# A change to a kernel

A Trainium2 kernel in raw Bass. Each change is traced through the code before it is run; then its result is given, and at the end why.

## The inputs

From the reference program:

~~~python
D_MODEL = 1024
BATCH = 1
SEQ = 256
DEPTH = 2
HEAD_DIM = 64
N_HEAD_SLOTS = D_MODEL // HEAD_DIM
MIX_WIDTH = N_HEAD_SLOTS * HEAD_DIM
HEADS_PER_MIXER = N_HEAD_SLOTS // 2
KV_HEADS = 2
GROUP = HEADS_PER_MIXER // KV_HEADS
HQ = HEADS_PER_MIXER * HEAD_DIM
KVW = KV_HEADS * HEAD_DIM
Q_BLOCK = 128
NSA_CMP_LEN = 32
NSA_CMP_STRIDE = 16
NSA_SEL_LEN = 64
NSA_SEL_TOP = 8
NSA_WINDOW = 512
NSA_FORCE = 1e4
SWA_WINDOW = 128
MOBA_BLOCK = 256
MOBA_TOP = 3
MOBA_Q_CHUNK = 32
REL_BUCKETS = 32
REL_MAX_DIST = 128
D_FF = ((8 * D_MODEL // 3 + 255) // 256) * 256
RMS_EPS = 1e-6
NEG = -1e30
AB_WIDTH = HQ + 6 * KVW + 3 * HEADS_PER_MIXER + HQ + 2 * KVW
CD_WIDTH = HQ + 2 * KVW + 3 * HQ
N_EVEN = (DEPTH + 1) // 2
N_ODD = DEPTH // 2
DEPTH_2 = 1
MIX_WIDTH_2 = D_MODEL
ATTN_WIDTH = MIX_WIDTH_2 // 2
N_Q_HEADS = ATTN_WIDTH // HEAD_DIM
N_KV_HEADS = 2
KV_WIDTH = N_KV_HEADS * HEAD_DIM
TOK_WIDTH = MIX_WIDTH_2 - ATTN_WIDTH
N_TOK_HEADS = TOK_WIDTH // HEAD_DIM
CHUNK = 128
def setup_inputs(seed=0):
    out = dict(first_inputs(seed))
    for name, value in second_inputs(seed + 1).items():
        if name != "x":
            out[name + "_2"] = value
    return out
def setup_inputs(seed=0):
    import zlib
    import numpy as np
    out = dict(_drawn_inputs(seed))
    spreads = {}
    factors = {'swa_sinks': 8.0,
     'b_ada_2': 5.744,
     'g_norm1_2': 5.083,
     'g_q_2': 8.0,
     'g_k_2': 8.0,
     'g_tok_v_2': 8.0,
     'b_s_2': 8.0,
     'g_attn_out_2': 7.397,
     'g_tok_out_2': 7.247,
     'g_norm2_2': 5.274,
     'b_conv_2': 8.0}
    for name, (base, spread) in spreads.items():
        noise = np.random.default_rng([zlib.crc32(name.encode()), seed]).standard_normal(out[name].shape)
        drawn = base * np.exp(spread * noise) if base else spread * noise
        out[name] = __import__('jax').numpy.asarray(drawn.astype(out[name].dtype))
    for name, factor in factors.items():
        out[name] = (out[name] * factor).astype(out[name].dtype)
    return out
~~~

## The kernel

This version passes the check below. Parts that the changes do not touch are left out, as marked.

~~~python
import math
from contextlib import ExitStack
import numpy as np
import concourse.bass as bass
from concourse import mybir
F32 = mybir.dt.float32
F32R = mybir.dt.float32r
ALU = mybir.AluOpType
ACT = mybir.ActivationFunctionType
AX = mybir.AxisListType.X
P = 128
D = 1024
KT = D // P
# ... lines 14 to 29 left out
AB_UNITS, CD_UNITS, SB_UNITS = 24, 26, 22
FFN_UNITS = 3 * FT
BASE = {}
_p = 0
for _name, _n in (("ab", AB_UNITS), ("f0", FFN_UNITS), ("cd", CD_UNITS), ("f1", FFN_UNITS),
                  ("sb", SB_UNITS), ("f2", FFN_UNITS)):
    BASE[_name] = _p
# ... lines 37 to 127 left out
def build_program(nc, A):
    with ExitStack() as ctx:
        def sb(name, shape, dt=F32):
# ... lines 131 to 182 left out
        bank = [ctx.enter_context(nc.psum_tensor(f"bank{i}", [P, 512], F32)) for i in range(8)]
# ... lines 184 to 220 left out
        misc_taken = sem("misc_taken")
# ... lines 222 to 285 left out
        eps_ready = sem("eps_ready")
        dve_done = sem("dve_done")
        act_done = sem("act_done")
        qk_sq = sem("qk_sq")
        qk_ms = sem("qk_ms")
        qk_rstd = sem("qk_rstd")
        qk_ln = sem("qk_ln")
        tables_ready = sem("tables_ready")
        tok_mixed = sem("tok_mixed")
        qk_rot = sem("qk_rot")
        qk_done = sem("qk_done")
        tokv_ms = sem("tokv_ms")
        tokv_rstd = sem("tokv_rstd")
        tokv_ready = sem("tokv_ready")
        tok_psum = sem("tok_psum")
        tok_ready = sem("tok_ready")
        tokms = sem("tokms")
        tokrstd = sem("tokrstd")
        an_in = sem("an_in")
        an_out = sem("an_out")
        mixf_ready = sem("mixf_ready")
        mixH_ready = sem("mixH_ready")
        out_ready = sem("out_ready")
        out_stored = sem("out_stored")
# ... lines 310 to 322 stand in the diff
        SCALED0 = {"cd": 0, "sb": 18}
        NUNITS = {"cd": CD_UNITS, "sb": SB_UNITS}
        AB_PROJ = [0, 1, 2, 6, 7, 8, 9, 10, 11, 12, 13, 14, 15]
        AB_TILE = [0, 1, 2, 3, 5, 6, 7, 8, 4, 9, 10, 11, 12]
        AB_NUMBER = {e: n for n, e in enumerate(AB_PROJ)}
        AB_STEPS = 15
        AB_FILL = [[8], [9], [10], [], [11], [12], [13], [14], [15], [16], [17], [18], [19, 20], [21, 22], [23]]
        def ab_split(s):
            return min(29, max(e for fill in AB_FILL[:s + 1] for e in fill) + 5)
        def ab_jobs(s):
            return min(JOBS_END["ab"], JOBS_END["start"] + (24 * (s + 1) + 13) // 14)
        def ab_heads(s):
            t, tiles = (s // 2, ((5, 2, 0), (5, 3, 1))[s % 2]) if s < 8 else (s - 8, (9, 4, 2))
            return t, tiles[0] + t, tiles[1], tiles[2]
        def ab_head(b):
            s = b // 2
            return ab_heads(s)[0] + 4 * (b % 2)
        AB_FT_STEP = [5, 6, 7, 9, 10, 11, 12, 13]
        Y_BANK = {"ab": 2}
        def ab_o_bank(f):
            return bank[6 + f % 2] if f < 4 else bank[7]
        def ab_score_bank(b):
            return bank[b % 2]
        def ab_turn_bank(b):
# ... lines 347 to 357 left out
        VALUES = {"cd": {e: e - 13 for e in range(13, 18)}, "sb": {0: 5, 1: 6, 2: 7, 3: 8, 10: 9}}
# ... lines 359 to 363 left out
        def unit_tile(phase, e):
            if e in VALUES[phase]:
                return sq[:, VALUES[phase][e] % 2, 0:S]
            return proj[:, e if phase == "cd" else SB_TILE[e], :]
# ... lines 368 to 397 left out
        TILE0 = {"f0": 0, "f1": FT, "f2": 2 * FT}
        START_JOBS = [(0, k, n * D) for n in (1, 0) for k in range(KT)]
        ON_TENSOR = (2, 9, 11, 13)
        ON_VECTOR = [q for q in range(2 * KT) if q not in ON_TENSOR]
        JOBS = [START_JOBS[q] + (acc0, START_JOBS[q][2]) for q in ON_VECTOR]
        JOBS_END = {"start": len(JOBS)}
        JOBS += [(1, k, n * D, acc0, n * D) for k in range(KT) for n in range(2)]
        JOBS_END["modA1"] = len(JOBS)
        JOBS += [(0, k, 2 * D, acc0, 2 * D) for k in range(KT)]
        JOBS_END["ab"] = len(JOBS)
        late_acc = strips[:, 6:8, :, :].rearrange("p a s j -> p (a s j)")
        def ffn_jobs(m):
            return ([(m + d, k, n * D, *((acc1, (n + 1) * D) if d == 1 else (acc0, n * D)))
                     for k in range(KT) for d in (1, 2) for n in range(2)]
                    + [(m, k, 2 * D, acc1, 0) for k in range(KT)])
        JOBS += ffn_jobs(1)
        JOBS_END["f0"] = len(JOBS)
        JOBS += [(2, k, 2 * D, acc0, 2 * D) for k in range(KT)]
        JOBS_END["cd"] = len(JOBS)
        JOBS += [(5, k, 2 * D, late_acc, 0) for k in range(KT)]
        JOBS_END["late"] = len(JOBS)
        JOBS += ffn_jobs(3)
        JOBS_END["f1"] = len(JOBS)
        JOBS += [(4, k, 2 * D, acc0, 2 * D) for k in range(KT)]
        JOBS_END["sb"] = len(JOBS)
        def cd_jobs(e):
# ... lines 424 to 431 stand in the diff
                return 0
            return 2 if t < 16 else TAIL_JOBS[t]
        def mod_column(m, j):
            if j >= 16:
                a, at = (acc1, 0) if m in (1, 3) else ((late_acc, 0) if m == 5 else (acc0, 2 * D))
                j -= 16
            else:
                a, at = (acc1, D) if m in (2, 4) else (acc0, 0)
            return a[:, at + j * P:at + (j + 1) * P]
        strips_flat = strips[:, :, :, :].rearrange("p a s j -> p (a s j)")
        spare_job = strips[:, 4:6, :, :].rearrange("p a s j -> p (a s j)")
        third = [acc1[:, n * D:(n + 1) * D] for n in range(3)]
        start_slots = [raw[:, 4, :], raw[:, 5, :], otok[:, 0, :], sn[:, :, :].rearrange("p a b -> p (a b)"),
                       pr[:, :, :].rearrange("p a b -> p (a b)"), otok[:, 1, :], modbuf[:, 0, :], modbuf[:, 1, :],
                       modbuf[:, 2, :], acc0[:, 2 * D:3 * D],
                       vt[:, :, :, :].rearrange("p q a b -> p (q a b)")[:, 0:D], third[0], third[1],
                       sn[:, :, :].rearrange("p a b -> p (a b)"),
                       strips_flat[:, 2 * D:3 * D], strips_flat[:, 3 * D:4 * D]]
        def job_value(d):
            if d < JOBS_END["ab"]:
                return 16 * ((d - JOBS_END["start"]) // 2 + 1)
            return 16 * ((d - JOBS_END["ab"]) // 4 + 1)
        def job_buffer(d):
            if d < JOBS_END["start"]:
                q = ON_VECTOR[d]
                return start_slots[q], start_full[q], 16
            if d < JOBS_END["ab"]:
                return modbuf[:, d % 2, :], mod_full[d % 2], job_value(d)
            n = (d - JOBS_END["ab"]) % 4
# ... lines 461 to 467 left out
        Y_UNIT = {"cd": BASE["cd"] + 18, "sb": BASE["sb"] + 14}
        FIDX = {"ab": 0, "f0": 1, "f1": 2, "f2": 3}
        def wait_y(eng, phase, b):
            if phase in Y_UNIT:
                wait_unit(eng, Y_UNIT[phase] + (2 * b + 1 if phase == "cd" else 4 + b))
            elif b < 3:
                eng.wait_ge(y_ready, 3 * FIDX[phase] + b + 1)
            else:
                wait_unit(eng, 23 if phase == "ab" else BASE[phase] + 3 * FT - 1)
# ... lines 477 to 495 left out
        def _(sp):
# ... lines 497 to 509 left out
            def load_job(d):
                m, k, col, _, _ = JOBS[d]
                if d >= JOBS_END["ab"] + 4:
                    sp.wait_ge(mod_used, d - 3)
                elif JOBS_END["start"] + 2 <= d < JOBS_END["ab"] + 2:
# ... lines 515 to 522 left out
            class Cursor:
                job = JOBS_END["start"]
            def jobs_upto(n):
                while Cursor.job < n:
                    load_job(Cursor.job)
                    Cursor.job += 1
# ... lines 529 to 555 left out
            jobs_upto(JOBS_END["start"] + 2)
            for p in range(12, 14):
                load_unit(p)
            for s in range(AB_STEPS):
                if s == 1:
                    sp.wait_ge(misc_psum, misc["cmpk"] + 1)
# ... lines 562 to 567 left out
                jobs_upto(ab_jobs(s))
            def ffn(phase, m):
                base = BASE[phase]
                d0 = JOBS_END["sb"] if phase == "f2" else JOBS_END[phase] - 5 * KT
                def step(t, i=None):
# ... lines 573 to 575 left out
                    if i is None:
                        if u < FT:
                            jobs_upto(Cursor.job + jobs_of(phase, u))
# ... lines 579 to 588 left out
                jobs_upto(Cursor.job + jobs_of(phase, 0))
# ... lines 590 to 599 left out
            for e in range(2, CD_UNITS):
                load_unit(BASE["cd"] + e + RING)
                jobs_upto(cd_jobs(e))
            ffn("f1", 3)
            for e in range(2, SB_UNITS):
                load_unit(BASE["sb"] + e + RING)
                jobs_upto(JOBS_END["f1"] + min(KT, 2 * e // 3))
# ... lines 607 to 614 left out
        def _(pool):
# ... lines 616 to 618 left out
            pool.wait_ge(misc_taken, misc["mod0h"] + 1)
# ... lines 620 to 624 left out
        def _(act):
# ... lines 626 to 643 left out
            def split_upto(n):
                while hi.at < min(n, N_UNITS):
                    split_high(hi.at)
                    hi.at += 1
# ... lines 648 to 659 left out
            def norm_a(a):
# ... lines 661 to 664 left out
                if a == 0:
                    split_upto(2)
                    for k in range(KT):
                        act.wait_ge(hf_ready, k + 1)
                        if k == 0:
                            act.wait_ge(misc_taken, misc["mod0h"] + 1)
                        nc.scalar.activation(hH[:, k, 0:S], tt[:, k, :], ACT.Identity,
                                             bias=mv[:, 0, k:k + 1]).then_inc(hH_ready, 1)
            def shift_high(a):
                act.wait_ge(misc_taken, misc[SHIFT_OF[a]] + 1)
# ... lines 675 to 677 left out
            def raw_high(a, k):
                act.wait_ge(x_ready, KT * (a - 1) + k + 1)
                nc.scalar.activation(hH[:, k, 0:S], x[:, k, :], ACT.Copy, scale=sc1[:, a, k:k + 1]).then_inc(hH_ready, 1)
            def raw_square(a, b):
                nc.scalar.activation(squares_buffer(1, b), xfl[:, b * 512:(b + 1) * 512],
                                     ACT.Square).then_inc(sq_ready, 1)
            def raw_a(a, base):
                n = NORMS.index(f"A{a}")
                shift_high(a)
                act.wait_ge(sq_used, 4 * n)
                for b in range(4):
                    raw_high(a, 2 * b)
                    raw_high(a, 2 * b + 1)
                    raw_square(a, b)
                split_upto(base + RING)
                norm_rstd(n)
            def norm_b(i, phase):
                n = NORMS.index(f"B{i}")
                squares(n, lambda b: wait_y(act, phase, b), lambda b: bank[Y_BANK.get(phase, 0) + b][:, :])
                norm_rstd(n)
            def take_proj(phase, e, dst, scale=1.0, func=ACT.Copy):
                wait_unit(act, BASE[phase] + e)
                nc.scalar.activation(dst, proj_bank(phase, e)[:, 0:S], func, scale=scale).then_inc(proj_done, 1)
            def unit_column(phase, e, scale=1.0):
# ... lines 702 to 708 stand in the diff
                nc.scalar.activation(dst, dst, func, bias=ucol[:, e % 2:e % 2 + 1]).then_inc(proj_done, 1)
            def exp_rows(a, buf, src_banks=None):
                act.wait_ge(neg_ready, a + 1)
                if src_banks is None:
                    cuts = ((0, P), (P, 3 * P))
                else:
                    cuts = ((0, S), (S, 2 * S))
                for q, (lo, up) in enumerate(cuts):
                    src = sn[:, buf, lo:up] if src_banks is None else src_banks[:, lo:up]
                    last = nc.scalar.activation(pr[:, buf, lo:up], src, ACT.Exp, bias=nm[:, a, q:q + 1],
                                                scale=-1.0, accum_out=sm[:, a, q:q + 1])
                last.then_inc(prob_ready, 1)
            def oT_high(o0, n=4):
                for b in range(n):
                    act.wait_ge(oT_psum, o0 + b + 1)
                    nc.scalar.activation(hH[:, 2 * b:2 * b + 2, 0:S], bank[4 + b][:, :].rearrange("p (k s) -> p k s", k=2),
                                         ACT.Copy).then_inc(oTH_ready, 1)
            def ffn(phase, norm):
                base = BASE[phase]
                g0 = TILE0[phase]
                def step(t, i=None):
                    def at(n, per):
                        return n if i is None else i * per + n
                    nxt = base + 3 * t + 6
# ... lines 733 to 787 left out
            act.wait_ge(misc_psum, misc["table"] + 1)
            for n in range(2):
                nc.scalar.activation(pt[:, n, :], bank[n][:, :], ACT.Copy).then_inc(misc_taken if n else table_half, 1)
            act.wait_ge(table_half, 1)
            act.wait_ge(misc_taken, misc["table"] + 1)
# ... lines 793 to 795 left out
            split_upto(3)
# ... lines 797 to 829 left out
            split_upto(6)
            for e in range(3):
# ... lines 832 to 836 left out
                split_upto(7 + e)
# ... lines 838 to 844 left out
            split_upto(11)
            ab_take(6)
            act.wait_ge(misc_psum, misc["gatesT"] + 1)
            nc.scalar.activation(small[:, 0:48], bank[7][:, 0:48], ACT.Exp, scale=-1.0).then_inc(misc_taken, 1)
            split_upto(12)
            ab_take(7)
            for s in range(AB_STEPS):
# ... lines 852 to 862 left out
                split_upto(ab_split(s))
# ... lines 864 to 876 left out
            split_upto(29)
            norm_b(0, "ab")
            raw_a(1, BASE["f0"])
            ffn("f0", 1)
            raw_a(2, BASE["cd"])
            base = BASE["cd"]
            end = base + CD_UNITS
            for e in range(18):
# ... lines 885 to 887 left out
                unit_column("cd", e, CD_SCALE[e])
                finish_unit("cd", e, unit_tile("cd", e))
# ... lines 890 to 902 left out
            split_upto(end + 5)
            norm_b(2, "cd")
            raw_a(3, BASE["f1"])
            ffn("f1", 3)
            raw_a(4, BASE["sb"])
            base = BASE["sb"]
            end = base + SB_UNITS
            def qk_unit(n):
                e = (8, 9, 11, 12, 13)[n]
                unit_column("sb", e)
                if n >= 2:
                    act.wait_ge(qk_ms, n - 1)
                nc.scalar.activation(tt[:, n % 2, :], unit_tile("sb", e), ACT.Square,
                                     bias=ucol[:, e % 2:e % 2 + 1]).then_inc(qk_sq, 1)
                finish_unit("sb", e, unit_tile("sb", e))
# ... lines 918 to 926 left out
            def exp_pair(t):
                for j in range(2):
                    a = 32 + 2 * t + j
                    act.wait_ge(neg_ready, a + 1)
                    if t >= 1:
                        act.wait_ge(pt_psum, a - 1)
                    for q in range(QT):
                        last = nc.scalar.activation(pr[:, j, q * S:(q + 1) * S], bank[j][:, q * S:(q + 1) * S], ACT.Exp,
                                                    bias=nm[:, 32 + t + 4 * j, q:q + 1],
                                                    scale=qrs[:, t, 2 * q + j:2 * q + j + 1],
                                                    accum_out=sm[:, 32 + t + 4 * j, q:q + 1])
                    last.then_inc(prob_ready, 1)
# ... lines 939 to 941 left out
                if t >= 1:
                    act.wait_ge(pv_done, a - 1)
                nc.scalar.activation(pt[:, 1, :], bank[3][:, :], ACT.Copy).then_inc(pt_ready, 1)
            def tok_square(t):
                act.wait_ge(tok_mixed, t + 1)
                nc.scalar.activation(tok_squares[t], proj[:, 5 + t, :], ACT.Square).then_inc(tok_ready, 1)
            def mix_high(n):
                b = MIX_ORDER[n]
                act.wait_ge(mixf_ready, n + 1)
                nc.scalar.activation(mix_dst(aH, hH, b), mix_src(b), ACT.Copy).then_inc(mixH_ready, 1)
            for e in range(8):
                unit_column("sb", e)
                finish_unit("sb", e, unit_tile("sb", e), ACT.Gelu_apprx_tanh)
            nc.scalar.preload_act_table_set("natural_log_exp_and_others")
            act.wait_ge(tokv_ms, 1)
            link(nc.scalar.activation(small[:, 16:32], small[:, 0:16], ACT.Ln, bias=epst[:, 0:1], scale=1.0 / HD))
            nc.scalar.activation(small[:, 32:48], small[:, 16:32], ACT.Exp, scale=-0.5).then_inc(tokv_rstd, 1)
            qk_unit(0)
            qk_unit(1)
            qk_rs(0)
            unit_column("sb", 10)
            finish_unit("sb", 10, unit_tile("sb", 10))
            qk_rs(1)
            qk_unit(2)
            tok_square(0)
            tok_square(1)
            exp_pair(0)
            tok_square(2)
            tok_square(3)
            qk_unit(3)
            qk_rs(2)
            copy_second(0)
            act.wait_ge(tokms, 1)
            link(nc.scalar.activation(lnms[:, :], bank[7][:, 0:S], ACT.Ln, bias=epst[:, 0:1], scale=1.0 / 512))
            nc.scalar.activation(lnms[:, :], lnms[:, :], ACT.Exp, scale=-0.5).then_inc(tokrstd, 1)
            exp_pair(1)
            qk_unit(4)
            mix_high(0)
            mix_high(1)
# ... lines 981 to 987 stand in the diff
            act.wait_ge(otok_ready, 2)
            for q in range(QT):
                link(nc.scalar.activation(sn[:, q, :], otok[:, q, 0:512], ACT.Square,
                                          accum_out=small[:, 48 + q:49 + q]))
            link(nc.scalar.activation(small[:, 50:52], small[:, 48:50], ACT.Ln, bias=epst[:, 0:1], scale=1.0 / 512))
            nc.scalar.activation(small[:, 52:54], small[:, 50:52], ACT.Exp, scale=-0.5).then_inc(an_in, 1)
            split_upto(base + 23)
            mix_high(2)
            mix_high(3)
            split_upto(base + 24)
            shift_high(5)
            act.wait_ge(sq_used, 4 * NORMS.index("A5"))
            for b in range(2):
                raw_high(5, 2 * b)
                raw_high(5, 2 * b + 1)
                raw_square(5, b)
                split_upto(base + 25 + b)
            act.wait_ge(x_ready, 4 * KT + 6)
            raw_square(5, 2)
            split_upto(end + 5)
            wait_unit(act, end - 1)
            for k in range(4, KT):
                raw_high(5, k)
            raw_square(5, 3)
            split_upto(end + RING)
# ... lines 1013 to 1016 left out
        def _(dve):
# ... lines 1018 to 1032 left out
            def split_upto(n):
                while lo.at < min(n, N_UNITS):
                    split_low(lo.at)
                    lo.at += 1
            def jobs_upto(n):
                while lo.job < n:
                    do_job(dve, V, lo.job)
                    lo.job += 1
            def take(name):
                dve.wait_ge(misc_psum, misc[name] + 1)
            def taken(ins):
                ins.then_inc(misc_taken, 1)
            def mod_vector(m, name, lo_, up):
# ... lines 1046 to 1050 left out
                dve.wait_ge(misc_taken, misc[name] + 1)
# ... lines 1052 to 1060 left out
            def mod_take(name):
                take(name)
                parts = MOD_COLUMNS[name]
                for m, lo_, up in parts:
                    last = V.tensor_tensor(mv[:, m, lo_:up], mod_bank(name)[:, lo_:up], modb[:, m, lo_:up], ALU.add)
                taken(last)
                dve.wait_ge(misc_taken, misc[name] + 1)
                for m, lo_, up in parts:
                    if lo_ <= KT < up:
                        w = normw[:, 2 * m if m < 4 else 8 + (m - 4), :]
                        V.scalar_tensor_tensor(out=sc1[:, m, :], in0=mv[:, m, KT:2 * KT], scalar=1.0, in1=w,
                                               op0=ALU.add, op1=ALU.mult).then_inc(sc_ready, 1)
                    elif up == 24 and m < 4:
                        link(V.tensor_tensor(gw1[:, m, :], mv[:, m, 2 * KT:24], normw[:, 2 * m + 1, :], ALU.mult))
                    elif up == 24:
                        link(V.tensor_copy(gw1[:, m, :], mv[:, m, 2 * KT:24]))
# ... lines 1077 to 1098 left out
            def norm_b(i, m, a, late, base):
# ... lines 1100 to 1111 left out
                mod_take(late)
# ... lines 1113 to 1123 left out
                split_upto(base + RING)
# ... lines 1125 to 1130 left out
            def take_unit(phase, e, scale=1.0):
                dve.wait_ge(ucol_ready, SCALED0[phase] + e + 1)
                if e == 0:
                    dve.wait_ge(rstd_ready, NORMS.index("A2" if phase == "cd" else "A4") + 1)
                n = VALUES[phase].get(e)
# ... lines 1136 to 1181 left out
            def ffn(phase, m):
                base = BASE[phase]
                g0 = TILE0[phase]
                d0 = JOBS_END["sb"] if phase == "f2" else JOBS_END[phase] - 5 * KT
                def job(n, t, i):
                    if i is None:
                        if n < jobs_of(phase, t):
                            jobs_upto(lo.job + 1)
# ... lines 1190 to 1256 left out
                if phase == "f1":
# ... lines 1258 to 1275 left out
            jobs_upto(8)
            mod_vector(0, "mod0s", 8, 16)
            jobs_upto(9)
# ... lines 1279 to 1286 left out
            jobs_upto(10)
            scaled(2)
            scaled(3)
            split_upto(1)
            jobs_upto(JOBS_END["start"])
            split_upto(2)
# ... lines 1293 to 1298 left out
            split_upto(6)
# ... lines 1300 to 1346 left out
            split_upto(7)
# ... lines 1348 to 1350 left out
            split_upto(9)
            take("gates")
            taken(V.tensor_copy(gates_f, bank[7][0:24, 0:S]))
            split_upto(11)
            dve.wait_ge(misc_taken, misc["gatesT"] + 1)
            link(V.tensor_scalar(small[:, 0:48], small[:, 0:48], 1.0, None, ALU.add))
            link(V.reciprocal(gt[:, :, :].rearrange("p q n -> p (q n)"), small[:, 0:48]))
            split_upto(12)
            dve.wait_ge(strips_landed, 16 * (P // COPIES))
            for s in range(AB_STEPS):
# ... lines 1361 to 1377 left out
                split_upto(ab_split(s))
# ... lines 1379 to 1385 left out
                if s == 3:
# ... lines 1387 to 1393 left out
                    dve.wait_ge(misc_taken, misc["cscore"] + 1)
# ... lines 1395 to 1411 left out
                jobs_upto(ab_jobs(s))
            split_upto(29)
            mod_take("modA1")
            norm_b(0, 0, 1, "modG0", BASE["f0"])
            ffn("f0", 1)
            mod_take("modA2")
            norm_b(1, 1, 2, "modG1", BASE["cd"])
            base = BASE["cd"]
            end = base + CD_UNITS
            for e in range(18):
                if e == 16:
                    neg_scores(24, 0)
                take_unit("cd", e, CD_SCALE[e])
                split_upto(min(base + e + 6, end + 5))
                if e - 1 in VALUES["cd"]:
                    values(VALUES["cd"][e - 1])
                jobs_upto(cd_jobs(e))
# ... lines 1429 to 1439 left out
            values(VALUES["cd"][17])
# ... lines 1441 to 1463 left out
            mod_take("modA3")
            oT_low(0)
            for e in range(18, CD_UNITS):
                split_upto(base + e + 5)
                jobs_upto(cd_jobs(e))
            split_upto(end + 5)
            norm_b(2, 2, 3, "modS3", BASE["f1"])
            ffn("f1", 3)
            mod_take("modA4")
            norm_b(3, 3, 4, "modG3", BASE["sb"])
            base = BASE["sb"]
            end = base + SB_UNITS
# ... lines 1476 to 1508 left out
                    dve.wait_ge(pv_done, a)
                V.tensor_copy(pt[:, 0, :], bank[2][:, :]).then_inc(pt_ready, 1)
            def token_mixed(t):
                dve.wait_ge(tok_psum, t + 1)
                u = proj[:, 5 + t, :]
                bs = bcast(param("bs")[:, t * P:(t + 1) * P].unsqueeze(1), [P, QT, P])
                dst = sn[:, t % 2, 0:S]
                link(V.tensor_tensor(dst.rearrange("p (c n) -> p c n", c=QT),
                                     bank[2 + t % 2][:, 0:S].rearrange("p (c n) -> p c n", c=QT), bs, ALU.add))
                V.tensor_tensor(u, dst, u, ALU.mult).then_inc(tok_mixed, 1)
            gout = param("gout")
            def token_scaled():
                dve.wait_ge(tokrstd, 1)
                for b in range(2):
                    for k in range(2):
                        t = 2 * b + k
                        last = V.scalar_tensor_tensor(out=proj[:, 5 + t, :], in0=proj[:, 5 + t, :],
                                                      scalar=gout[:, 4 + t:5 + t], in1=lnms[:, :],
                                                      op0=ALU.mult, op1=ALU.mult)
                    last.then_inc(mixf_ready, 1)
            def mix_low(n):
                b = MIX_ORDER[n]
                dve.wait_ge(mixH_ready, n + 1)
                V.tensor_tensor(mix_dst(aL, hL, b), mix_src(b), mix_dst(aH, hH, b).bitcast(F32),
# ... lines 1533 to 1539 stand in the diff
                if 2 <= e <= 5:
                    values(5 + e - 2)
                if e == 4:
                    for out, src in ((cos_k, const("cos")), (rot_k, const("rot"))):
                        link(V.tensor_scalar(out, src, param("gqk")[:, 1:2], None, ALU.mult))
                    for table in (const("cos"), const("rot")):
                        V.tensor_scalar(table, table, qgain[:, 0:1], None, ALU.mult).then_inc(tables_ready, 1)
                if e == 6:
                    dve.wait_ge(v_ready, 9)
                    for q in range(QT):
                        v2 = vt[:, q, 1:5, :].rearrange("p a b -> p (a b)")
                        link(V.tensor_tensor(sn[:, q, :], v2, v2, ALU.mult))
                    V.tensor_reduce(small[:, 0:16], sn[:, :, :].rearrange("p q (h d) -> p (q h) d", d=HD), AX,
                                    ALU.add).then_inc(tokv_ms, 1)
# ... lines 1554 to 1560 stand in the diff
            rope(0)
# ... lines 1562 to 1577 stand in the diff
            mix_low(0)
            mix_low(1)
            rope(3)
# ... lines 1581 to 1600 stand in the diff
                                ALU.mult).then_inc(an_out, 1)
            split_upto(base + 22)
            for b in range(2):
                dve.wait_ge(oT_psum, 4 + b + 1)
                for k in range(2):
                    last = V.tensor_scalar(sn[:, b, k * S:(k + 1) * S], bank[4 + b][:, k * S:(k + 1) * S],
                                           gout[:, 2 * b + k:2 * b + k + 1], None, ALU.mult)
                last.then_inc(mixf_ready, 1)
            mix_low(2)
            mix_low(3)
            shift_low(5)
            for b in range(4):
                split_upto(min(base + 24 + b, end + 5))
                residual("sb", 4, b)
                for k in {0: (0, 1), 1: (2, 3), 3: (4, 5, 6, 7)}.get(b, ()):
                    raw_low(5, k)
            ffn("f2", 5)
            for b in range(4):
                residual("f2", 5, b)
                if b >= 1:
                    add_pair(NORMS.index("A6"), b - 1)
            add_pair(NORMS.index("A6"), 3)
            norm_a(6)
        @block.tensor
        def _(pe):
            mm = nc.tensor.matmul
            def unit_ready(p, i=None):
                c, n = cls(p)
                pe.wait_ge(lo_ready[c], n if i is None else i * 2 + n)
            def three(out, lhs_h, lhs_l, rhs_h, rhs_l, start, stop):
                mm(out, lhs_h, rhs_h, start=start, stop=False, skip_group_check=True)
                mm(out, lhs_h, rhs_l, start=False, stop=False, skip_group_check=True)
                return mm(out, lhs_l, rhs_h, start=False, stop=stop, skip_group_check=True)
            def misc_free(name):
                if misc[name] > 0:
                    pe.wait_ge(misc_taken, misc[name])
            def sum_square(n, b):
                if b == 0 and n >= 1:
                    pe.wait_ge(rstd_ready, n)
                buf = squares_buffer(n, b)
                if n in PAIRED:
                    pe.wait_ge(pair_ready, 4 * PAIRED.index(n) + b + 1)
                    mm(bank[6][:, 0:S], ones, buf[:, 0:S], start=(b == 0), stop=(b == 3),
                       skip_group_check=True).then_inc(sq_used, 1)
                    return
                pe.wait_ge(sq_ready, 4 * n + b + 1)
                mm(bank[6][:, 0:S], ones, buf[:, 0:S], start=(b == 0), stop=False, skip_group_check=True)
                mm(bank[6][:, 0:S], ones, buf[:, S:2 * S], start=False, stop=(b == 3),
                   skip_group_check=True).then_inc(sq_used, 1)
            def norm_sums(name):
# ... lines 1651 to 1657 stand in the diff
                    for j in range(lo_, up):
                        last = mm(mod_bank(name)[:, j:j + P], mod_column(m, j), ones, start=True, stop=True,
                                  skip_group_check=True)
                last.then_inc(misc_psum, 1)
            def project(phase, e):
                p = BASE[phase] + e
                if e >= 4:
                    pe.wait_ge(unit_scaled, SCALED0[phase] + (e - 3 if e < 6 else e - 1))
                unit_ready(p)
                slot = p % RING
                H3 = wH[:, slot, :].rearrange("p (k n) -> p k n", k=KT)
                L3 = wL[:, slot, :].rearrange("p (k n) -> p k n", k=KT)
                out = proj_bank(phase, e)[:, 0:HW]
                for k in range(KT):
                    last = three(out, H3[:, k], L3[:, k], hH[:, k], hL[:, k], k == 0, k == KT - 1)
                last.then_inc(unit_used[p % 3], 1)
            def first_pair(p0, outs, a, width):
                n = NORMS.index(f"A{a}")
                slots = [(p0 + e) % RING for e in range(2)]
                for e in range(2):
                    unit_ready(p0 + e)
                if a >= 1:
                    pe.wait_ge(misc_taken, misc[FIRST_AFTER[a]] + 1)
                for k in range(KT):
                    pe.wait_ge(h_ready, KT * a + k + 1)
                    for e in range(2):
                        cols = slice(k * P, (k + 1) * P)
                        last = three(outs[e][:, 0:width], wH[:, slots[e], cols], wL[:, slots[e], cols],
                                     hH[:, k, 0:width], hL[:, k, 0:width], k == 0, k == KT - 1)
                        if k == KT - 1:
                            last.then_inc(unit_used[(p0 + e) % 3], 1)
                    if a >= 1 and k in (3, 5):
                        sum_square(n, (k - 3) // 2)
# ... lines 1691 to 1697 stand in the diff
                    pe.wait_ge(proj_done, PROJ0[phase] + e + 1)
                    if n not in (0, 1, 5, 6, 9):
                        pe.wait_ge(v_ready, n - 1)
                    for q in range(QT):
                        last = nc.tensor.transpose(turn_bank(n)[:, q * P:(q + 1) * P],
                                                   sq[:, n % 2, q * P:(q + 1) * P], ident)
                    last.then_inc(v_turned, 1)
            def y_unit(phase, m, p):
                unit_ready(p)
                slot = p % RING
                H3 = wH[:, slot, :].rearrange("p (k n) -> p k n", k=KT)
                L3 = wL[:, slot, :].rearrange("p (k n) -> p k n", k=KT)
                out = bank[m // 2][:, (m % 2) * S:(m % 2 + 1) * S]
                for k in range(KT):
                    if m == 0 and k % 2 == 0:
                        pe.wait_ge(oT_ready, k // 2 + 1)
                    last = three(out, H3[:, k], L3[:, k], hH[:, k, 0:S], hL[:, k, 0:S], k == 0, k == KT - 1)
                last.then_inc(unit_used[p % 3], 1)
            OT0 = 4
            def token_out(i, p):
                unit_ready(p)
                pe.wait_ge(oT_ready, OT0 + i // 2 + 1)
                slot = p % RING
                for m in range(KT):
                    last = three(bank[m // 2][:, (m % 2) * S:(m % 2 + 1) * S], wH[:, slot, m * P:(m + 1) * P],
# ... lines 1723 to 1754 left out
            def turn_otok(phase_n):
                pe.wait_ge(otok_ready, phase_n)
                for b in range(4):
                    if b == 3:
                        pe.wait_ge(misc_taken, misc["modA3"] + 1)
# ... lines 1760 to 1768 left out
            def ffn(phase, a):
                base = BASE[phase]
# ... lines 1771 to 1813 left out
                if phase != "f2":
                    mod_sum({"f0": "modA2", "f1": "modA4"}[phase])
# ... lines 1816 to 1858 left out
            pe.wait_ge(mod_used, JOBS_END["start"])
# ... lines 1860 to 1935 left out
            def ab_pv(s):
# ... lines 1937 to 1941 left out
                if s == 2:
                    pe.wait_ge(misc_taken, misc["cscore"] + 1)
# ... lines 1944 to 1995 left out
            for s in range(AB_STEPS):
# ... lines 1997 to 2012 left out
                for n, e in enumerate(AB_FILL[s]):
                    if e < 16:
                        ab_project(e)
                    else:
                        if e == 23:
                            mod_sum("modA1")
# ... lines 2019 to 2042 left out
            pe.wait_ge(misc_taken, misc["modA1"] + 1)
            norm_sums("B0")
            mod_sum("modG0")
# ... lines 2046 to 2048 left out
            mod_sum("modG1")
# ... lines 2050 to 2060 left out
            base = BASE["cd"]
            for e in range(18):
                if e == 16:
                    pe.wait_ge(proj_done, PROJ0["cd"] + 15)
                    scores(24, 0, 0, 4)
                if e == 17:
                    pe.wait_ge(proj_done, PROJ0["cd"] + 16)
# ... lines 2068 to 2070 left out
                elif e >= 2:
                    project("cd", e)
                turn_values("cd", e - 1)
# ... lines 2074 to 2090 left out
            turn_values("cd", 17)
            for s in range(H + 2):
# ... lines 2093 to 2096 left out
                if 1 <= s <= H:
                    if s == 1:
                        pe.wait_ge(misc_taken, misc["modG1"] + 1)
# ... lines 2100 to 2107 left out
            mod_sum("modA3")
            turn_otok(1)
            for m in range(KT):
                y_unit("cd", m, base + 18 + m)
            norm_sums("B2")
            mod_sum("modS3")
            keep_clock(bank[5], 6)
            ffn("f1", 3)
            norm_sums("B3")
            mod_sum("modG3")
# ... lines 2118 to 2181 left out
                for n in range(2):
                    h = 2 * t + n
                    for c in range(QT):
                        last = mm(bank[2 + t % 2][n * HD:(n + 1) * HD, c * P:(c + 1) * P],
                                  vt[:, c, 1 + t, n * HD:(n + 1) * HD], wst[:, h, :], start=True, stop=True,
                                  skip_group_check=True)
                last.then_inc(tok_psum, 1)
            base = BASE["sb"]
            first_pair(base, (bank[4], bank[5]), 4, HW)
            for e in range(2, 8):
                project("sb", e)
                turn_values("sb", e - 2)
            project("sb", 8)
            project("sb", 9)
            qk_sums(0)
            project("sb", 10)
            qk_sums(1)
            token_mix(0)
            token_mix(1)
            project("sb", 11)
            pe.wait_ge(qk_done, 1)
            turn_values("sb", 10)
            pair_scores(0)
            project("sb", 12)
            token_mix(2)
# ... lines 2207 to 2214 stand in the diff
            project("sb", 13)
            pair_pv(0)
            qk_sums(3)
            pair_turn(1)
# ... lines 2219 to 2236 stand in the diff
                                f = 2 * b + n
                                last = nc.tensor.transpose(bank[4 + b][:, n * S + q * P:n * S + (q + 1) * P],
                                                           otok[:, q, f * P:(f + 1) * P], ident)
                        last.then_inc(oT_psum, 1)
                token_out(i, base + 14 + i)
            for b in range(4):
                attention_out(b, base + 18 + b)
            ffn("f2", 5)
            norm_sums("A6")
def kernel(**inputs):
    import concourse.bacc as _bacc
    from concourse.bass_utils import run_bass_kernel_spmd as _run
    a = {k: np.asarray(v) for k, v in inputs.items()}
    heads = [n for t in range(4) for n in (t, t + 4)]
    paired = np.concatenate([np.arange(h * HD, (h + 1) * HD) for h in heads])
    units = np.zeros((N_UNITS, P, UW), np.float32)
    def columns(at, w, cols):
        for n in range(len(cols) // P):
            sel = w[:, cols[n * P:(n + 1) * P]]
            units[at + n] = sel.reshape(KT, P, P).transpose(1, 0, 2).reshape(P, UW)
        return at + len(cols) // P
    r = np.arange
    w = a["w_in_ab"][0]
    cuts = dict(zip(("qa", "kc", "vc", "ks", "vs", "kw", "vw", "ga", "qb", "kb", "vb"),
                    np.cumsum([0, 512, 128, 128, 128, 128, 128, 128, 24, 512, 128])))
    p = BASE["ab"]
# ... lines 2263 to 2271 left out
    p = columns(BASE["cd"], w, paired)
# ... lines 2273 to 2278 left out
    p = columns(BASE["sb"], w, 1280 + r(512))
# ... lines 2280 to 2288 left out
    for name, wi, wo in (("f0", a["ffn_w_in"][0], a["ffn_w_out"][0]), ("f1", a["ffn_w_in"][1], a["ffn_w_out"][1]),
                         ("f2", a["w_up_2"][0], a["w_down_2"][0])):
        for t in range(FT):
            columns(BASE[name] + 3 * t, wi, t * P + r(P))
            columns(BASE[name] + 3 * t + 1, wi, FF + t * P + r(P))
            units[BASE[name] + 3 * t + 2] = wo[t * P:(t + 1) * P]
# ... lines 2295 to 2351 left out
~~~

## The check

Each version is built for the chip and then run in the instruction-level simulator with its race detector on. The run must end, and the outputs must be finite and agree with the reference within bounds. A version can fail by a data race, a semaphore race, a deadlock, NaN or inf, wrong values, a read of memory that it has not written, or a refusal by the build. The simulator fills memory that was never written with NaN and refuses most reads of bytes that still belong to an earlier tile.

## Change 1, to the kernel above

~~~diff
--- before.py
+++ after.py
@@ -310,13 +310,14 @@
         PAIRED = [1, 3, 5, 7, 10]
         NORMS = ["A0", "B0", "A1", "B1", "A2", "B2", "A3", "B3", "A4", "A5", "A6"]
         MISC = ["table", "mod0s", "mod0h", "bc", "gates", "gatesT", "cmpk", "cmpv", "vrep", "cscore",
-                "modA1", "modG0", "modA2", "modG1", "modA3", "modS3", "modA4", "modG3", "modA5", "modG5"]
+                "modA1", "modG0", "modA2", "modG1", "modA3", "modS3", "modA4", "modG3", "modA5", "modG5", "modG4"]
         MOD_COLUMNS = {"modA1": ((1, 0, 16),), "modG0": ((0, 16, 24),), "modA2": ((2, 0, 16),), "modG1": ((1, 16, 24),),
                        "modA3": ((3, 8, 16), (2, 16, 24)), "modS3": ((3, 0, 8),), "modA4": ((4, 0, 16),),
-                       "modG3": ((3, 16, 24),), "modA5": ((5, 0, 8), (4, 16, 24)), "modG5": ((5, 8, 16), (5, 16, 24))}
+                       "modG3": ((3, 16, 24),), "modA5": ((5, 0, 16),), "modG5": ((5, 16, 24),),
+                       "modG4": ((4, 16, 24),)}
         SHIFT_OF = {1: "modA1", 2: "modA2", 3: "modS3", 4: "modA4", 5: "modA5"}
         def mod_bank(name):
-            return bank[{"modA1": 6, "modA5": 4, "modG5": 5}.get(name, 7)]
+            return bank[{"modA1": 6, "modG5": 4, "modG4": 5}.get(name, 7)]
         misc = {name: i for i, name in enumerate(MISC)}
         PROJ0 = {"ab": 0, "cd": 13, "sb": 31}
         NPROJ = {"ab": 13, "cd": 18, "sb": 14}
@@ -424,8 +425,8 @@
             return JOBS_END["f0"] + min(2 * e // 3 if e < 18 else e - 7, 2 * KT)
         JOBS_FOR = {"modA1": JOBS_END["modA1"], "modG0": JOBS_END["ab"], "modA2": JOBS_END["f0"] - KT,
                     "modG1": JOBS_END["f0"], "modA3": JOBS_END["cd"], "modS3": JOBS_END["cd"],
-                    "modA4": JOBS_END["f1"] - KT, "modG3": JOBS_END["f1"], "modA5": JOBS_END["sb"],
-                    "modG5": JOBS_END["sb"]}
+                    "modA4": JOBS_END["f1"] - KT, "modG3": JOBS_END["f1"], "modA5": JOBS_END["f1"],
+                    "modG5": JOBS_END["late"], "modG4": JOBS_END["sb"]}
         TAIL_JOBS = {16: 2, 17: 2, 18: 1, 19: 1, 20: 1, 21: 1}
         def jobs_of(phase, t):
             if phase == "f2":
@@ -702,7 +703,7 @@
                 wait_unit(act, BASE[phase] + e)
                 nc.scalar.activation(ucol[:, e % 2:e % 2 + 1], proj_bank(phase, e)[:, S:S + 1], ACT.Copy,
                                      scale=scale).then_inc(ucol_ready, 1)
-                split_upto(min(BASE[phase] + e + 6, BASE[phase] + NUNITS[phase] + 5))
+                split_upto(BASE[phase] + min(e + 6, NUNITS[phase] + 5 if phase == "cd" else 16))
                 act.wait_ge(ucol_ready, SCALED0[phase] + e + 1)
                 act.wait_ge(unit_scaled, SCALED0[phase] + e + 1)
             def finish_unit(phase, e, dst, func=ACT.Identity):
@@ -981,7 +982,9 @@
             qk_rs(3)
             copy_second(1)
             qk_rs(4)
+            split_upto(base + 18)
             exp_pair(2)
+            split_upto(base + 20)
             copy_second(2)
             exp_pair(3)
             copy_second(3)
@@ -1533,7 +1536,7 @@
                                 ALU.subtract).then_inc(oT_ready, 1)
             def sb_unit(e):
                 take_unit("sb", e)
-                split_upto(min(base + e + 6, end + 5))
+                split_upto(base + min(e + 6, 14))
             link(V.tensor_scalar(qgain[:, 0:1], param("gqk")[:, 0:1], 0.125, None, ALU.mult))
             for e in range(8):
                 sb_unit(e)
@@ -1554,7 +1557,6 @@
                 jobs_upto(JOBS_END["f1"] + 2 * e // 3)
             sb_unit(8)
             token_values(0)
-            jobs_upto(JOBS_END["f1"] + 5)
             sb_unit(9)
             token_values(1)
             dve.wait_ge(tables_ready, 2)
@@ -1562,16 +1564,17 @@
             sb_unit(10)
             rope(1)
             token_mixed(0)
-            token_mixed(1)
-            jobs_upto(JOBS_END["f1"] + 6)
             sb_unit(11)
             values(9)
+            token_mixed(1)
             pair_max(0)
+            sb_unit(12)
             token_mixed(2)
             token_mixed(3)
-            sb_unit(12)
             rope(2)
             copy_first(0)
+            mod_take("modA5")
+            split_upto(base + 15)
             pair_max(1)
             token_scaled()
             sb_unit(13)
@@ -1581,20 +1584,22 @@
             copy_first(1)
             rope(4)
             pair_max(2)
+            split_upto(base + 18)
             jobs_upto(JOBS_END["sb"])
             copy_first(2)
             pair_max(3)
+            mod_take("modG5")
+            split_upto(base + 20)
             copy_first(3)
             dve.wait_ge(prob_ready, 40)
             row_factor(32, None)
-            mod_take("modA5")
             dve.wait_ge(pv_done, 40)
             for q in range(QT):
                 ins = V.tensor_tensor(otok[:, q, 0:512].rearrange("p (h d) -> p h d", d=HD),
                                       bank[6 + q][:, :].rearrange("p (h d) -> p h d", d=HD),
                                       bcast(rg[:, :, q:q + 1], [P, H, HD]), ALU.mult)
             ins.then_inc(otok_ready, 1)
-            mod_take("modG5")
+            mod_take("modG4")
             dve.wait_ge(an_in, 1)
             for q in range(QT):
                 V.tensor_scalar(otok[:, q, 0:512], otok[:, q, 0:512], small[:, 52 + q:53 + q], None,
@@ -1651,7 +1656,7 @@
                 for b in range(4):
                     sum_square(NORMS.index(name), b)
             def mod_sum(name):
-                if name != "modG5":
+                if name not in ("modG5", "modG4"):
                     misc_free(name)
                 pe.wait_ge(mod_used, JOBS_FOR[name])
                 for m, lo_, up in MOD_COLUMNS[name]:
@@ -1691,7 +1696,7 @@
                 if a >= 1:
                     sum_square(n, 2)
                     sum_square(n, 3)
-            FIRST_AFTER = {1: "modG0", 2: "modG1", 3: "modS3", 4: "modG3", 5: "modG5"}
+            FIRST_AFTER = {1: "modG0", 2: "modG1", 3: "modS3", 4: "modG3", 5: "modG4"}
             def turn_values(phase, e):
                 n = VALUES[phase].get(e)
                 if n is not None:
@@ -2207,8 +2212,10 @@
             token_mix(3)
             qk_sums(2)
             pair_turn(0)
+            mod_sum("modA5")
             pair_scores(1)
             pe.wait_ge(tok_ready, 4)
+            pe.wait_ge(misc_taken, misc["modA5"] + 1)
             for t in range(4):
                 last = mm(bank[7][:, 0:S], ones, tok_squares[t], start=(t == 0), stop=(t == 3), skip_group_check=True)
             last.then_inc(tokms, 1)
@@ -2219,18 +2226,18 @@
             qk_sums(4)
             pair_scores(2)
             pair_pv(1)
-            mod_sum("modA5")
+            mod_sum("modG5")
             pair_turn(2)
             pair_scores(3)
             pair_pv(2)
-            mod_sum("modG5")
+            mod_sum("modG4")
             pair_turn(3)
             pair_pv(3)
             pe.wait_ge(pt_ready, 40)
             for i in range(4):
                 if i == 3:
                     pe.wait_ge(an_out, 2)
-                    pe.wait_ge(misc_taken, misc["modG5"] + 1)
+                    pe.wait_ge(misc_taken, misc["modG4"] + 1)
                     for b in range(2):
                         for n in range(2):
                             for q in range(QT):
~~~

### Trace

1. The hunks in order.
 - MISC gains "modG4" (index 20). MOD_COLUMNS makes modA5 = (5, 0..16), modG5 = (5, 16..24) and modG4 = (4, 16..24). mod_bank puts modA5 in bank 7, modG5 in bank 4 and modG4 in bank 5.
 - JOBS_FOR: modA5 waits on mod_used at JOBS_END["f1"], modG5 at "late", modG4 at "sb".
 - ACT unit_column: the sb split is capped at base+16.
 - ACT tail: split_upto(base+18) and split_upto(base+20) are added around exp_pair(2).
 - DVE sb_unit: the split is capped at base+14.
 - DVE: jobs_upto(f1+5) and jobs_upto(f1+6) are removed.
 - DVE: token_mixed(1) moves after values(9), and sb_unit(12) moves before token_mixed(2) and token_mixed(3). mod_take("modA5") and split_upto(base+15) follow copy_first(0).
 - DVE: split_upto(base+18), split_upto(base+20), mod_take("modG5") and mod_take("modG4") are placed later.
 - PE: mod_sum skips misc_free for modG5 and modG4. FIRST_AFTER[5] is modG4. mod_sum("modA5") follows pair_turn(0), the token sum gains a misc_taken wait, and the later mod_sum calls and the i == 3 wait are renamed.

2. Sources of the modulation columns. modA5 reads m=5, j below 16, so mod_column gives acc0 at 0. In ffn_jobs(3), d=2 yields `(acc0, n*D)` for m+d = 5, so both halves finish inside JOBS_END["f1"]. modG5 reads late_acc, complete at "late", which is below "f1". modG4 reads acc0 at 2*D, written by the eight (4, k, 2*D) jobs, complete at "sb". Each wait covers its source.

3. misc_taken arithmetic. misc["modA5"] = 18, modG5 = 19, modG4 = 20. The DVE takes them in the order modA5, modG5, modG4, so the counts reach 19, 20 and 21. The PE's added wait is for 19 before the `bank[7][:, 0:S]` token sum. The DVE's bank 7 read of modA5 is therefore finished before the ones-matmul rewrites that bank, which closes that conflict. mod_take("modA5") writes mv[5] and sc1[5] in full: the tuple (5, 0, 16) satisfies `lo_ <= KT < up`. shift_high(5) waits for 19 and comes later.

4. Do the removed jobs_upto calls starve the loader? In the DVE's e loop jobs reach f1 + 14//3 = f1+4. SP's last job, index 7, waits for `mod_used, d - 3` = f1+4, which has been reached. The last four jobs run at jobs_upto(JOBS_END["sb"]), and their loads wait for nothing the DVE has not already supplied through mod_used.

5. Weight splits. The RING value is not printed. The initial split_upto(6) before any take, and the final split_upto(end+RING) after wait_unit(end-1), both fit 6. On that reading unit base+19 takes the slot of base+13, which the PE projects before pair_scores(2). A value of 5 would put base+19 in the slot of base+14, a token_out unit. The verdict does not need this place.

6. Now the reordered DVE sequence against the ACT sequence. On the DVE: sb_unit(11), values(9), token_mixed(1), pair_max(0), sb_unit(12), token_mixed(2), token_mixed(3). On ACT, outside every hunk: qk_unit(2), tok_square(0), tok_square(1), exp_pair(0), tok_square(2), tok_square(3), qk_unit(3). Question: does each wait find its increment ahead of it on the other engine?

7. token_mixed(1) first. tok_square(1) waits for `tok_mixed, t + 1` = 2. Before it the DVE needs sb_unit(11), whose wait is `ucol_ready, SCALED0["sb"] + e + 1` = 18+12 = 30. qk_unit(2) calls unit_column("sb", 11), and that increment precedes tok_square(0). values(9) depends on turn_values("sb", 10), whose proj_done comes from finish_unit 10, earlier still on ACT. No cycle appears here.

8. exp_pair(0) waits for neg_ready, supplied by pair_max(0) after token_mixed(1), with pair_scores(0) issued on the PE before project 12. ACT then passes exp_pair(0).

9. sb_unit(12) next. take_unit begins with `dve.wait_ge(ucol_ready, SCALED0[phase] + e + 1)`, which is 18+13 = 31. Printed increments of ucol_ready come from ACT's unit_column, one per unit. There are 18 for cd, 8 for e = 0..7, then e = 8, 9, 10 and 11, giving 30. The 31st is unit_column("sb", 12) inside qk_unit(3), with e = (8, 9, 11, 12, 13)[3] = 12.

10. Can ACT reach qk_unit(3)? Ahead of it stands tok_square(2) with `act.wait_ge(tok_mixed, 3)`. The third tok_mixed increment is the last instruction of token_mixed(2), which the DVE issues only after sb_unit(12). The DVE holds at ucol_ready 30 of 31 while ACT holds at tok_mixed 2 of 3. Waits sit in each engine's own in-order stream, and the Trainium skill gives ScalarE and VectorE strict FIFO queues, so neither can pass its wait.

11. Could another engine break the ring? The PE can finish project 12 and token_mix(2), but it increments unit_used and tok_psum there, not ucol_ready or tok_mixed. In the version before, token_mixed(2) and token_mixed(3) stood ahead of sb_unit(12), so ACT got its 3 and 4 and then issued column 12. The swap alone closes the cycle.

12. Remaining places. modG5 in bank 4 and modG4 in bank 5 follow the last sb projections. Part of the bank map (proj_bank, turn_bank, qk_sums) is left out, so those banks stay undecided. They are used by the PE after the point of step 10: the PE stops no later than its wait for tok_ready 4, before mod_sum("modG5").

13. Weighing. Column placement, counts and job loads close. The ring between tok_square(2) on ACT and sb_unit(12) on the DVE is certain on every schedule and is met before the later bank reuse. The forecast is a hang in the sb phase.

Verdict before the run: it deadlocks (chance of passing: 3 in 100).

### Result

The version deadlocked.

~~~text
DeadlockException: Deadlock detected!
simulate(): machine quiescent with 29 timeline(s) still parked — deadlock:
  core 0 I-10728: parked on SemWait { wait: SyncWait { sync_type: semaphore, id: 96, ant_name: Some("barrier_Pool_Activation_PE_DVE_SP_gather"), wait_mode: sem_ge_imm, wait_value: Some(4), wait_reg: None }, receive_overhead_ns: 8 }
  core 0 I-2201: parked on SemWait { wait: SyncWait { sync_type: semaphore, id: 223, ant_name: Some("tok_mixed"), wait_mode: sem_ge_imm, wait_value: Some(3), wait_reg: None }, receive_overhead_ns: 8 }
  core 0 I-4224: parked on SemWait { wait: SyncWait { sync_type: semaphore, id: 162, ant_name: Some("ucol_ready"), wait_mode: sem_ge_imm, wait_value: Some(31), wait_reg: None }, receive_overhead_ns: 7 }
  core 0 I-711: parked on SemWait { wait: SyncWait { sync_type: semaphore, id: 115, ant_name: Some("lo_ready1"), wait_mode: sem_ge_imm, wait_value: Some(66), wait_reg: None }, receive_overhead_ns: 0 }
[cut]
~~~

## Trying a fix

Steps 9 and 10 found this fault: ACT is parked on `tok_mixed` 3, the DVE on `ucol_ready` 31. Moving `sb_unit(12)` ahead of `token_mixed(2)` set it off. With ACT's order kept, the repair must supply both squares' inputs before the DVE waits for column 12.

~~~diff
--- before.py
+++ after.py
@@ -1569,7 +1569,7 @@
             token_mixed(1)
             pair_max(0)
-            sb_unit(12)
             token_mixed(2)
             token_mixed(3)
+            sb_unit(12)
             rope(2)
             copy_first(0)
~~~

`token_mixed(2)` and `token_mixed(3)` now raise `tok_mixed` to 4, so ACT reaches `unit_column("sb", 12)` and supplies count 31. `token_mixed(1)` still follows `values(9)`, whose inputs ACT issued earlier. The moved modulation sums, bank reuse and later splits now run for the first time. Their counts close on printed lines, but left-out bank maps and loader waits leave some risk of a hidden race. Chance of passing: 82 in 100.

The patched version passed the check.

The run confirms that the patch cures the deadlock; the patched version was not run on a chip. It adds no order beyond the earlier kernel's and gives up only the early `sb_unit(12)`. Moving `qk_unit(3)` ahead of `tok_square(2)` would be another place. No hunk was tested alone.

## Why change 1 failed

The deciding rule comes from the code: each engine's increment sits behind its own wait for the other. The Trainium skill's strict FIFO for ScalarE and VectorE gives no way past, so a chip would hang too (not run). Before the change, `token_mixed(2)` and `token_mixed(3)` preceded `sb_unit(12)`, which let ScalarE pass both squares and issue `unit_column("sb", 12)`.

The trace in hindsight. Steps 9 and 10 decided the verdict, and their counts hold. Step 3 makes a false claim: it says modA5 "writes mv[5] and sc1[5] in full". Its tuple (5, 0, 16) fills columns 0 to 15 of `mv[:, 5]`; columns 16 to 23 come from modG5. `sc1[:, 5]` is whole. The counts f1+4 in step 4 and 19, 20, 21 in step 3 hold. Step 5 read `RING` from printed splits, and step 12 left the banks undecided; neither carried the verdict, and the failing run settles neither. The patched version passed with those lines unchanged, so the check found no fault there, which proves nothing about the chip.

To carry over. When one engine's calls are reordered across semaphore handshakes, list the other engine's unchanged order beside it and check that each wait's increment is not issued behind another wait that only a call still to come on the reordered engine can satisfy.
